# PE ordering for the split last output-projection tile and the token-major turns around it

A Trainium2 kernel in raw Bass, reviewed for correctness before it was run.

## The reference

~~~python
import math
import jax, jax.numpy as jnp
from jax import lax
import numpy as np
D_MODEL = 1024
BATCH = 1
SEQ = 512
DEPTH = 1
N_META = 16
BLOCK = 128
PAD = BLOCK - N_META
HEAD_DIM = 64
N_HEADS_A = 8
N_KV_A = 2
GROUP_A = N_HEADS_A // N_KV_A
WINDOW = 128
N_HEADS_B = 8
T5_BUCKETS = 32
T5_MAX_DIST = 128
PEER_HEADS = 8
PEER_NKEYS = 128
PEER_EXPERTS = PEER_NKEYS * PEER_NKEYS
PEER_DQ = 256
PEER_TOPK = 16
PEER_CHUNK = 128
LN_EPS = 1e-5
NEG = -1e30
DEEPNORM_ALPHA = (2 * DEPTH) ** 0.25
DEEPNORM_BETA = (8 * DEPTH) ** -0.25
FORGET_BIAS = 3.0
W_QA = N_HEADS_A * HEAD_DIM
W_KA = N_KV_A * HEAD_DIM
W_B = N_HEADS_B * HEAD_DIM
IN_SIZES = (W_QA, W_KA, W_KA, W_B, W_B, W_B, N_HEADS_B, D_MODEL, D_MODEL)
IN_VALUE_COLS = (False, False, True, False, False, True, False, False, False)
IN_COLS = W_QA + 2 * W_KA + 3 * W_B + N_HEADS_B + 2 * D_MODEL
kernel_name = 'hybrid_swa_fox_peer_block'
def layer_norm(x, g, b):
    xf = x.astype(jnp.float32)
    mu = jnp.mean(xf, axis=-1, keepdims=True)
    xc = xf - mu
    var = jnp.mean(xc * xc, axis=-1, keepdims=True)
    y = xc * lax.rsqrt(var + LN_EPS) * g.astype(jnp.float32) + b.astype(jnp.float32)
    return y.astype(x.dtype)
def t5_bucket(n):
    max_exact = T5_BUCKETS // 2
    nf = jnp.maximum(n, 1).astype(jnp.float32)
    large = max_exact + (jnp.log(nf / max_exact) / math.log(T5_MAX_DIST / max_exact)
                         * (T5_BUCKETS - max_exact)).astype(jnp.int32)
    large = jnp.minimum(large, T5_BUCKETS - 1)
    return jnp.where(n < max_exact, n, large)
def sliding_window_attention(q, k, v, sinks, rel_table):
    B, P = q.shape[0], q.shape[1]
    nb = P // BLOCK
    qb = q.reshape(B, nb, BLOCK, N_KV_A, GROUP_A, HEAD_DIM)
    kb = k.reshape(B, nb, BLOCK, N_KV_A, HEAD_DIM)
    vb = v.reshape(B, nb, BLOCK, N_KV_A, HEAD_DIM)
    def with_prev(t):
        prev = jnp.pad(t, ((0, 0), (1, 0), (0, 0), (0, 0), (0, 0)))[:, :-1]
        return jnp.concatenate([prev, t], axis=2)
    kk, vv = with_prev(kb), with_prev(vb)
    s = jnp.einsum('bnqhgd,bnkhd->bnhgqk', qb, kk).astype(jnp.float32) * (HEAD_DIM ** -0.5)
    qi = jnp.arange(BLOCK)[:, None] + BLOCK
    kj = jnp.arange(2 * BLOCK)[None, :]
    dist = qi - kj
    bias = rel_table[t5_bucket(jnp.maximum(dist, 0))]
    bias = bias.reshape(BLOCK, 2 * BLOCK, N_KV_A, GROUP_A).transpose(2, 3, 0, 1).astype(jnp.float32)
    kabs = jnp.arange(nb)[:, None] * BLOCK - BLOCK + kj
    valid = (dist >= 0) & (dist < WINDOW) & (kabs[:, None, :] >= PAD)
    s = jnp.where(valid[None, :, None, None], s + bias, NEG)
    sink = jnp.broadcast_to(
        sinks.reshape(N_KV_A, GROUP_A)[None, None, :, :, None, None].astype(jnp.float32),
        s.shape[:-1] + (1,))
    p = jax.nn.softmax(jnp.concatenate([s, sink], axis=-1), axis=-1)[..., :-1]
    o = jnp.einsum('bnhgqk,bnkhd->bnqhgd', p.astype(v.dtype), vv)
    return o.reshape(B, P, N_HEADS_A * HEAD_DIM)
def forgetting_attention(q, k, v, log_f):
    B, P = q.shape[0], q.shape[1]
    nb = P // BLOCK
    c = jnp.cumsum(log_f, axis=1).transpose(0, 2, 1)
    outs = []
    for n in range(nb):
        q0, q1 = n * BLOCK, (n + 1) * BLOCK
        s = jnp.einsum('bqhd,bkhd->bhqk', q[:, q0:q1], k[:, :q1]).astype(jnp.float32) * (HEAD_DIM ** -0.5)
        s = s + (c[:, :, q0:q1, None] - c[:, :, None, :q1])
        qidx = jnp.arange(q0, q1)[:, None]
        kidx = jnp.arange(q1)[None, :]
        valid = (kidx <= qidx) & (kidx >= PAD)
        p = jax.nn.softmax(jnp.where(valid, s, NEG), axis=-1)
        outs.append(jnp.einsum('bhqk,bkhd->bqhd', p.astype(v.dtype), v[:, :q1]))
    return jnp.concatenate(outs, axis=1).reshape(B, P, N_HEADS_B * HEAD_DIM)
def mixer_sublayer(h, w_in, b_in, sinks, rel_table, w_pa, w_pb, w_o):
    B, L, _ = h.shape
    z = h @ w_in + b_in
    offs = np.cumsum(IN_SIZES)[:-1].tolist()
    qa, ka, va, qb, kb, vb, fb, ga, gb = jnp.split(z, offs, axis=-1)
    def heads(t, n_heads):
        t = jnp.pad(t, ((0, 0), (PAD, 0), (0, 0)))
        return t.reshape(B, PAD + L, n_heads, HEAD_DIM)
    log_f = jnp.pad(jax.nn.log_sigmoid(fb.astype(jnp.float32)), ((0, 0), (PAD, 0), (0, 0)))
    oa = sliding_window_attention(heads(qa, N_HEADS_A), heads(ka, N_KV_A), heads(va, N_KV_A),
                                  sinks, rel_table)[:, PAD:]
    ob = forgetting_attention(heads(qb, N_HEADS_B), heads(kb, N_HEADS_B), heads(vb, N_HEADS_B),
                              log_f)[:, PAD:]
    merged = jax.nn.sigmoid(ga) * (oa @ w_pa) + jax.nn.sigmoid(gb) * (ob @ w_pb)
    return merged @ w_o
def peer_ffn(h, w_q, sub_keys, u, v):
    B, L, D = h.shape
    T = B * L
    n_chunks = -(-T // PEER_CHUNK)
    xt = jnp.pad(h.reshape(T, D), ((0, n_chunks * PEER_CHUNK - T), (0, 0))).reshape(n_chunks, PEER_CHUNK, D)
    K = PEER_TOPK
    def chunk(xc):
        q = (xc @ w_q).reshape(PEER_CHUNK, PEER_HEADS, 2, PEER_DQ // 2)
        sc = jnp.einsum('chpd,hpkd->chpk', q, sub_keys).astype(jnp.float32)
        top_s, top_i = lax.top_k(sc, K)
        cand = top_s[:, :, 0, :, None] + top_s[:, :, 1, None, :]
        best_s, best_flat = lax.top_k(cand.reshape(PEER_CHUNK, PEER_HEADS, K * K), K)
        ia = jnp.take_along_axis(top_i[:, :, 0], best_flat // K, axis=-1)
        ib = jnp.take_along_axis(top_i[:, :, 1], best_flat % K, axis=-1)
        expert = ia * PEER_NKEYS + ib
        g = jax.nn.softmax(best_s, axis=-1).astype(xc.dtype)
        u_sel = u[expert]
        v_sel = v[expert]
        a = jax.nn.gelu(jnp.einsum('cd,chkd->chk', xc, u_sel), approximate=False) * g
        return jnp.einsum('chk,chkd->cd', a, v_sel)
    out = lax.map(chunk, xt)
    return out.reshape(n_chunks * PEER_CHUNK, D)[:T].reshape(B, L, D)
def setup_inputs(seed: int = 0) -> dict:
    key = jax.random.key(seed)
    ks = jax.random.split(key, 24)
    f32 = jnp.float32
    D = D_MODEL
    beta = DEEPNORM_BETA
    nrm = lambda k, shape, s: jax.random.normal(k, shape, f32) * s
    x = nrm(ks[0], (BATCH, SEQ, D), 1.0)
    meta_tokens = nrm(ks[1], (N_META, D), 1.0)
    emb_ln_g = 1.0 + nrm(ks[2], (D,), 0.02)
    emb_ln_b = nrm(ks[3], (D,), 0.02)
    rel_bias = nrm(ks[4], (T5_BUCKETS, N_HEADS_A), 0.5)
    in_keys = jax.random.split(ks[5], len(IN_SIZES))
    w_in = jnp.concatenate(
        [nrm(kk, (DEPTH, D, n), D ** -0.5 * (beta if isv else 1.0))
         for kk, n, isv in zip(in_keys, IN_SIZES, IN_VALUE_COLS)], axis=-1)
    b_in = nrm(ks[6], (DEPTH, IN_COLS), 0.02)
    f0 = W_QA + 2 * W_KA + 3 * W_B
    b_in = b_in.at[:, f0:f0 + N_HEADS_B].add(FORGET_BIAS)
    attn_sinks = nrm(ks[7], (DEPTH, N_HEADS_A), 0.5)
    w_pa = nrm(ks[8], (DEPTH, W_QA, D), W_QA ** -0.5 * beta)
    w_pb = nrm(ks[9], (DEPTH, W_B, D), W_B ** -0.5 * beta)
    w_o = nrm(ks[10], (DEPTH, D, D), D ** -0.5 * beta)
    ln1_g = 1.0 + nrm(ks[11], (DEPTH, D), 0.02)
    ln1_b = nrm(ks[12], (DEPTH, D), 0.02)
    peer_wq = nrm(ks[13], (DEPTH, D, PEER_HEADS * PEER_DQ), D ** -0.5)
    peer_subkeys = nrm(ks[14], (DEPTH, PEER_HEADS, 2, PEER_NKEYS, PEER_DQ // 2), (PEER_DQ // 2) ** -0.5)
    peer_u = nrm(ks[15], (DEPTH, PEER_EXPERTS, D), D ** -0.5 * beta)
    peer_v = nrm(ks[16], (DEPTH, PEER_EXPERTS, D), beta)
    ln2_g = 1.0 + nrm(ks[17], (DEPTH, D), 0.02)
    ln2_b = nrm(ks[18], (DEPTH, D), 0.02)
    return {'x': x, 'meta_tokens': meta_tokens, 'emb_ln_g': emb_ln_g, 'emb_ln_b': emb_ln_b,
            'rel_bias': rel_bias, 'w_in': w_in, 'b_in': b_in, 'attn_sinks': attn_sinks,
            'w_pa': w_pa, 'w_pb': w_pb, 'w_o': w_o, 'ln1_g': ln1_g, 'ln1_b': ln1_b,
            'peer_wq': peer_wq, 'peer_subkeys': peer_subkeys, 'peer_u': peer_u, 'peer_v': peer_v,
            'ln2_g': ln2_g, 'ln2_b': ln2_b}
def reference(x, meta_tokens, emb_ln_g, emb_ln_b, rel_bias, w_in, b_in, attn_sinks, w_pa, w_pb, w_o,
              ln1_g, ln1_b, peer_wq, peer_subkeys, peer_u, peer_v, ln2_g, ln2_b):
    B = x.shape[0]
    meta = jnp.broadcast_to(meta_tokens[None].astype(x.dtype), (B, N_META, D_MODEL))
    h = layer_norm(jnp.concatenate([meta, x], axis=1), emb_ln_g, emb_ln_b)
    for l in range(DEPTH):
        y = mixer_sublayer(h, w_in[l], b_in[l], attn_sinks[l], rel_bias, w_pa[l], w_pb[l], w_o[l])
        h = layer_norm(DEEPNORM_ALPHA * h + y, ln1_g[l], ln1_b[l])
        y = peer_ffn(h, peer_wq[l], peer_subkeys[l], peer_u[l], peer_v[l])
        h = layer_norm(DEEPNORM_ALPHA * h + y, ln2_g[l], ln2_b[l])
    return h[:, N_META:]
_drawn_inputs = setup_inputs
def setup_inputs(seed=0):
    import zlib
    import numpy as np
    out = dict(_drawn_inputs(seed))
    spreads = {}
    factors = {'meta_tokens': 21.143,
     'rel_bias': 3.852,
     'attn_sinks': 64.0,
     'ln2_g': 8.243,
     'ln2_b': 8.334}
    for name, (base, spread) in spreads.items():
        noise = np.random.default_rng([zlib.crc32(name.encode()), seed]).standard_normal(out[name].shape)
        drawn = base * np.exp(spread * noise) if base else spread * noise
        out[name] = __import__('jax').numpy.asarray(drawn.astype(out[name].dtype))
    for name, factor in factors.items():
        out[name] = (out[name] * factor).astype(out[name].dtype)
    return out
~~~

## The kernel before

This version failed with a data race:

~~~text
PsumBankConflict: PSUM bank conflict (core 0): PE WRITE(psS) and the earlier DVE READ(psS) both use PSUM bank 0, partitions 0-31, and nothing orders them: the earlier instruction is DVE instruction #458 and engine PE is only synchronized with DVE instructions through #455. Two engines may not access one 2048-byte PSUM bank within the same 32-partition quadrant at the same time, reads included and whether or not their bytes overlap (here partitions 0-127 on DVE and 0-127 on PE): the bank is one single-ported RAM per partition and the hardware does not arbitrate. On trn2 the NEFF runs to completion and NRT reports TRAINIUM_NC_ERROR_TYPE_PSUM_COLLISION (NRT_EXEC_COMPLETED_WITH_ERR, code 1004), a colliding read can return corrupted data and a colliding Activation or DVE write is mostly dropped; measured for every pairing of a PE write, an Activation read or write and a DVE read or write in one block, clean across quadrants and across banks. Order the two with a semaphore wait, or put them on different banks. (neuron-cc's scheduler fences such pairs, in a pass concourse does not run; Tile serializes the accesses to each PSUM bank.)
[cut]
~~~

Parts that the change does not touch are left out, as marked.

~~~python
from contextlib import ExitStack
import numpy as np
import concourse.bass as bass
from concourse import mybir
P = 128
D = 1024
SEQ = 512
META = 16
COLS = SEQ + META
HALF = COLS // 2
KT = D // P
NBLK = SEQ // P
HEADS = 8
HD = 64
NKEYS = 128
TOPK = 16
BUCKETS = 32
EPS = 1e-5
ALPHA = 2.0 ** 0.25
NEG = -1e30
LOWEST = -3.0e38
GATE_SCALE = 2.0 ** 15
RING = 4
N_PROJ = 18
B_GATE = N_PROJ + 1
QUAD = 32
N_EARLY = 3
N_MERGE = 24
N_OUT = 8
N_PQ = 16
FIRST_MERGE = N_PROJ
N_GATE = 2 * KT - 1
SIDE_GATES = N_GATE - 2
FIRST_MIX = FIRST_MERGE + 2 * KT
FIRST_OUT = FIRST_MERGE + N_MERGE
FIRST_PQ = FIRST_OUT + N_OUT
FIRST_U = FIRST_PQ + N_PQ
FIRST_V = FIRST_U + NKEYS
UNITS = 2 * NBLK * HEADS
EXTRA = 16
PARTS = P // EXTRA
DENSE = SEQ - P - EXTRA
LAST = FIRST_V + NKEYS
PADDED = 64
CHUNK = 8
BATCHES = DENSE // CHUNK
STORED = 16
STORES = DENSE // STORED
STORE_PARTS = 4
VGROUP = 8
GATE_PARTS = 4
HALF_SEQ = 256
PART = -(-23 // GATE_PARTS)
GATHERS = 7
SLOTS = HEADS * TOPK
MORE = SLOTS // PARTS
COLUMNS = SLOTS + MORE
NEAR, FAR_COLS = 4, 4
CANDS = NEAR * TOPK + (TOPK - NEAR) * FAR_COLS
DECODE = [4, 16, 48, 84]
TURN = [None, 21, 57, 93]
BATCH_AT = [23 + 2 * b for b in range(16)] + [59 + 2 * b for b in range(16)] + [95 + b for b in range(14)]
LOW_BY_ACT = 32
GATE_AT = [at + (3 if b < LOW_BY_ACT else 2) for b, at in enumerate(BATCH_AT)]
SEARCHES = sorted([(FIRST_PQ + 4 + 2 * h, FIRST_PQ + 5 + 2 * h, 0, h) for h in range(HEADS)] +
# ... lines 66 to 68 left out
UNIT_FIRST = [first for first, _, _, _ in SEARCHES]
UNIT_SECOND = [second for _, second, _, _ in SEARCHES]
DOT, AXPY = 0, 1
HALF_SLOTS = SLOTS // 2
ITEMS = ([(DOT, j) for j in range(HALF_SLOTS)] +
# ... lines 74 to 78 left out
DOTS_DONE = [max(i + 1 for i, it in enumerate(ITEMS) if it == (DOT, j)) for j in range(COLUMNS)]
COEF = 16
FIRST_ROWS = 0
# ... lines 82 to 112 left out
AHEAD = 3
ITEMS_AT = [0]
# ... lines 115 to 120 left out
ALU = mybir.AluOpType
ACT = mybir.ActivationFunctionType
AX = mybir.AxisListType
C_ID, C_MASK, C_IOTA, C_IOTA16, C_EPS, C_ONE, C_SUM = 0, 128, 256, 384, 400, 401, 402
C_COLS = 402 + EXTRA
# ... lines 126 to 145 left out
def unit_of(u):
    window = u < UNITS // 2
    n, h = (u % (UNITS // 2)) // HEADS, u % HEADS
    tile, half = (h // 4 * 2 + h % 2, h // 2 % 2) if window else (h // 2, h % 2)
    return window, n, h, tile, half
def pieces_of(u):
    window, n, _, _, _ = unit_of(u)
# ... lines 153 to 158 left out
PAIRED = UNITS // 2
STEPS = [(u, u + 1) for u in range(0, PAIRED, 2)] + [(u,) for u in range(PAIRED, UNITS)]
N_STEPS = len(STEPS)
# ... lines 162 to 167 left out
TILES = [3] * 24 + [2] * 8 + [3, 3, 3, 3, 2, 2, 1, 2] + [2, 2, 1, 0, 2, 2, 2, 2]
# ... lines 169 to 179 left out
def build(nc, x, meta, consts, buckets, outside, norm_cols, b_cols, rel_bias, sinks, w_forget, w_proj, w_merge, w_out,
          w_pq, subkeys, u_exp, v_exp, u_rows, norm_rows, out):
    ctx = ExitStack()
    with ctx:
        def sem(name):
            return ctx.enter_context(nc.semaphore(name))
        def place(stack, **specs):
            return [stack.enter_context(nc.sbuf_tensor(n, s, t)) for n, (s, t) in specs.items()]
# ... lines 188 to 267 left out
        psS = ctx.enter_context(nc.psum_tensor("psS", [P, 2, 2 * SEQ], F32))
        psT = ctx.enter_context(nc.psum_tensor("psT", [P, 2 * SEQ], F32))
        psO = ctx.enter_context(nc.psum_tensor("psO", [P, 2, SEQ], F32))
# ... lines 271 to 280 left out
        w_dram = nc.dram_tensor("w_dram", [P, HEADS, 3 * P], F32).ap()
        c_dram = nc.dram_tensor("c_dram", [HEADS, COLS], F32).ap()
        sc_dram = nc.dram_tensor("sc_dram", [NBLK, P, 2 * HEADS * NKEYS], F32).ap()
        gelu_dram = nc.dram_tensor("gelu_dram", [NKEYS, P, DENSE], F32).ap()
        gates_dram = nc.dram_tensor("gates_dram", [NKEYS // VGROUP, P, STORES, VGROUP * STORED], F32).ap()
        idx_dram = nc.dram_tensor("idx_dram", [EXTRA, SLOTS], U32).ap()
        g_dram = nc.dram_tensor("g_dram", [EXTRA, SLOTS], F32).ap()
# ... lines 288 to 305 left out
        out_half = sem("out_half")
        r_done, h_done = sem("r_done"), sem("h_done")
        r_turned, r_stats_done, var1_done, std1_done = sem("r_turned"), sem("r_stats_done"), sem("var1_done"), sem("std1_done")
        rs1_done, unit_dve, unit_act, unit_turned = (
# ... lines 310 to 370 left out
        def gate_input(v):
            half = N_GATE // 2
            return early_gates[:, v, :] if v < half else late_gates[:, v - half, :]
        def exp_count(s):
            return sum(2 if unit_of(u)[0] else 1 for step in STEPS[:s + 1] for u in step)
# ... lines 376 to 433 left out
        def _(pool):
# ... lines 435 to 445 left out
            pool.dma_start(ckB[:, :, :].rearrange("p h c -> p (h c)"),
                           c_dram.rearrange("h c -> (h c)").partition_broadcast(P)).then_inc(ck_in, 16)
            pool.wait_ge(r_done, N_OUT + 1)
            pool.dma_start(sk_raw[:, :, :], subkeys).then_inc(keys_in, 16)
            for q in range(N_PQ):
# ... lines 451 to 471 left out
        def _(act):
# ... lines 473 to 519 left out
            for s in range(N_STEPS + 4):
                if s < N_STEPS:
# ... lines 522 to 524 left out
                    for u, first in placed(s):
                        window, n, h, tile, half = unit_of(u)
                        if window:
                            nc.scalar.activation(sexp[:, u:u + 1], snk[:, 0, h:h + 1], ACT.Exp,
# ... lines 529 to 706 left out
        def _(dve):
            own = Chain(dve, dve_step)
            V = nc.vector
# ... lines 710 to 794 left out
            for s in range(N_STEPS + 5):
# ... lines 796 to 807 left out
                if s < N_STEPS:
                    u, count = STEPS[s][0], len(STEPS[s])
                    window, n, h, tile, half = unit_of(u)
                    L = width_of(u)
                    S = psS[:, s % 2, 0:count * L].rearrange("p (g k) -> p g k", g=count)
# ... lines 813 to 880 left out
            for m in range(KT):
# ... lines 882 to 889 left out
                V.scalar_tensor_tensor(acc[:, m, :], acc[:, m, :], ALPHA, psS[:, m % 2, 0:SEQ],
                                       ALU.mult, ALU.add).then_inc(r_done, 1)
            dve.wait_ge(out_half, 1)
            V.scalar_tensor_tensor(acc[:, KT - 1, 0:HALF_SEQ], acc[:, KT - 1, 0:HALF_SEQ], ALPHA, banks[2][:, 0:HALF_SEQ],
                                   ALU.mult, ALU.add).then_inc(r_done, 1)
            dve.wait_ge(r_stats_done, 3)
            dve.wait_ge(r_turned, 4)
            last_stats((0, 1))
            dve.wait_ge(slab_used, FIRST_OUT + KT)
            V.scalar_tensor_tensor(acc[:, KT - 1, HALF_SEQ:], acc[:, KT - 1, HALF_SEQ:], ALPHA, banks[0][:, 0:HALF_SEQ],
                                   ALU.mult, ALU.add).then_inc(r_done, 1)
            dve.wait_ge(r_turned, 5)
            last_stats((2, 3))
# ... lines 903 to 993 left out
            def decode(t, p):
# ... lines 995 to 1004 left out
                own.link(V.tensor_tensor(twos, twos, toph[:, p, :, :].unsqueeze(2).to_broadcast(
                    [P, SLOTS, TOPK // 2, 2]), ALU.mult))
                for half in (8, 4, 2):
                    own.link(V.tensor_tensor(eq[:, :, 0:half, :], eq[:, :, 0:half, :], eq[:, :, half:2 * half, :], ALU.add))
                ins = V.tensor_tensor(heads_of(keys[:, p, :]), eq[:, :, 0, :], eq[:, :, 1, :], ALU.add)
                if p == 0:
# ... lines 1011 to 1206 left out
        def _(pe):
# ... lines 1208 to 1223 left out
                        pe.wait_ge(xT_done, k - 1)
                    for t in range(NBLK):
                        if k == 0 and t < NBLK - 1:
                            pe.wait_ge(norm_done, t + 2)
                        elif k == 0:
                            pe.wait_ge(norm_act, 1)
                        turn(psS[:, k % 2, t * P:(t + 1) * P], xin[:, t, k * P:(k + 1) * P], ident)
                    if k == 0:
                        pe.wait_ge(norm_act, 2)
                    turn(psS[:, k % 2, SEQ:COLS], xin[0:META, NBLK, k * P:(k + 1) * P],
                         ident[0:META, 0:META]).then_inc(turned, 1)
                if k >= 1:
                    j = k - 1
                    pe.wait_ge(xT_done, k)
                    if j == 0:
                        pe.wait_ge(w_f_in, 16)
                    each = COLS * QUAD // P
                    for b in range(P // QUAD):
                        last = mm(psT[b * QUAD:b * QUAD + HEADS, 0:each], w_f[:, j * HEADS:(j + 1) * HEADS],
                                  xT[:, j % 2, b * each:(b + 1) * each], start=j == 0, stop=j == KT - 1)
                    last.then_inc(forget_mm, 1)
                    pe.wait_ge(hT_lo_done, k)
                    for n in range(N_EARLY):
                        if j == 0:
                            pe.wait_ge(lo_done, n + 1)
                        last = slab(n, n, banks[5 + n], tokens, tokens_lo, [(j, j)], ends=(j == 0, j == KT - 1))
                        if j == KT - 1:
                            last.then_inc(slab_used, 1)
            pe.wait_ge(xT_done, KT)
            for n in range(N_EARLY, N_PROJ):
                pe.wait_ge(lo_done, n + 1)
                if n >= N_EARLY + 2:
                    pe.wait_ge(evacuated, n - 1)
                if n == N_EARLY + 2:
                    pe.wait_ge(bias_in, 64)
                    mm(psO[0:HEADS, 0, 0:3 * P], relb[:, :], buck[:, :], start=True, stop=True).then_inc(w_mm, 1)
                if 1 <= n + 1 <= 4 or 7 <= n + 1 <= 10:
                    last = slab(n, n % RING, psS[:, n % 2, 0:SEQ], tokens, tokens_lo, all_k)
                else:
                    for b in range(2):
                        half = slice(b * HALF, (b + 1) * HALF)
                        last = slab(n, n % RING, psS[:, n % 2, b * SEQ:b * SEQ + HALF], lambda k: hT_hi[:, k, half],
                                    lambda k: hT_lo[:, k, half], all_k)
                last.then_inc(slab_used, 1)
                if n == 6:
                    pe.wait_ge(c_done, 1)
                    for b in range(NBLK):
                        last = turn(psO[:, 1, b * HEADS:(b + 1) * HEADS], logf[:, 5, b * P:(b + 1) * P],
                                    ident[0:HEADS, 0:HEADS])
                    last.then_inc(c_turned, 1)
            pe.wait_ge(evacuated, N_PROJ - 1)
            for b in range(NBLK + 1):
                if 2 <= b < NBLK:
                    pe.wait_ge(v_ready, b - 1)
                for f in range(5):
                    if b == 0 and f == 4:
                        pe.wait_ge(evacuated, N_PROJ)
                    if b < NBLK:
                        last = turn(psS[:, b % 2, f * P:(f + 1) * P], vT[:, f, b * P:(b + 1) * P], ident)
                    else:
                        last = turn(psT[0:META, f * P:(f + 1) * P], vT[:, f, SEQ:COLS], ident)
                last.then_inc(v_turned, 1)
            def key_runs(u):
                runs = []
                for c, width, b in pieces_of(u):
                    k = 0 if b is None else META + b * P
                    if runs and runs[-1][2] == k:
                        runs[-1] = (*runs[-1][:2], k + width)
                    else:
                        runs.append((c, k, k + width))
                c, k0, k1 = runs[-1]
                if c + k1 - k0 > SEQ:
                    runs[-1:] = [(c, k0, k0 + SEQ - c), (SEQ, k0 + SEQ - c, k1)]
                return runs
            def gate_tile(done):
                v, k = done // KT, done % KT
                if k == 0:
                    pe.wait_ge(lo_done, FIRST_MERGE + v + 1)
                    if v >= 2:
                        pe.wait_ge(gate_in_done, v - 1)
                    if v >= SIDE_GATES:
                        pe.wait_ge(o_hi_done, 2 * NBLK - 2 + v - SIDE_GATES)
                        pe.wait_ge(o_lo_done, 2 * NBLK - 2 + v - SIDE_GATES)
                last = slab(FIRST_MERGE + v, (FIRST_MERGE + v) % RING, gate_bank(v), tokens, tokens_lo,
                            [(k, k)], ends=(k == 0, k == KT - 1))
                if k == KT - 1:
                    last.then_inc(slab_used, 1)
            def value_places(s):
                blocks = sum(b is not None for _, _, b in pieces_of(STEPS[s][0]))
                return [(u, s, i * P * blocks, i) for i, u in enumerate(STEPS[s])]
            def values_of(parts):
                pieces = pieces_of(parts[0][0])
                for a, (_, _, b) in enumerate(pieces):
                    ends = dict(start=a == 0, stop=a == len(pieces) - 1)
                    for u, s, first, at_meta in parts:
                        window, n, h, tile, half = unit_of(u)
                        w = u // HEADS
                        if w >= 2 and h == 0 and a == 0:
                            pe.wait_ge(o_hi_done, w - 1)
                            pe.wait_ge(o_lo_done, w - 1)
                            if w == 2 * NBLK - 1:
                                pe.wait_ge(gate_in_done, SIDE_GATES + 1)
                        f = half * HD if window else P + h * HD
                        dst = psO[HD * half:HD * half + HD, w % 2, tile * P:(tile + 1) * P]
                        if b is None:
                            slot, at = meta_slot(s, at_meta)
                            last = mm(dst, vM[:, f:f + HD], pM[:, slot, at, :], **ends)
                        else:
                            at = first + P * sum(c is not None for _, _, c in pieces[:a])
                            last = mm(dst, vN[:, b, f:f + HD], pT[:, s % 3, at:at + P], **ends)
                        if a == len(pieces) - 1 and u == STEPS[s][-1]:
                            last.then_inc(pv_mm, 1)
            for s in range(-1, N_STEPS + 2):
                r = s + 1
                if r < N_STEPS:
                    if r >= 2:
                        pe.wait_ge(exp_done, exp_count(r - 2))
                    else:
                        pe.wait_ge(v_ready, NBLK - 1 + r)
                    for u, first in placed(r):
                        window, n, h, tile, half = unit_of(u)
                        rows = slice(HD * half, HD * half + HD)
                        if width_of(u) > SEQ:
                            pe.wait_ge(gate_in_done, SIDE_GATES - r % 2)
                        q = (qaT if window else qbT)[rows, tile, n * P:(n + 1) * P]
                        for c, k0, k1 in key_runs(u):
                            k = kaT[rows, k0:k1] if window else kbT[rows, tile, k0:k1]
                            last = mm(psS[:, r % 2, first + c:first + c + k1 - k0], q, k, start=True, stop=True)
                    last.then_inc(s_mm, 1)
                for done in range(tiles_before(max(s, 0)), tiles_before(s + 1)):
                    gate_tile(done)
                if 1 <= s <= N_STEPS:
                    pe.wait_ge(p_done, s)
                    if s == 1:
                        pe.wait_ge(v_ready, NBLK + 1)
                    if s >= 2:
                        pe.wait_ge(pT_done, s - 1)
                        pe.wait_ge(pM_done, max(1, meta_count(s - 2)))
                    at = at_meta = 0
                    for _, c, width, b in pieces_at(s - 1):
                        src = pexp[:, (s - 1) % 2, c:c + width]
                        if b is None:
                            last = turn(psT[0:META, SEQ + at_meta:SEQ + at_meta + P], src, ident)
                            at_meta += P
                        else:
                            last = turn(psT[:, at:at + P], src, ident)
                            at += P
                    last.then_inc(p_turned, 1)
                if s == N_STEPS:
                    n = FIRST_MERGE + N_GATE
                    pe.wait_ge(lo_done, n + 1)
                    slab(n, n % RING, psS[:, 1, SEQ:], tokens, tokens_lo, all_k[:2], ends=(True, False))
                if s >= 2:
                    pe.wait_ge(pT_done, s - 1)
                    pe.wait_ge(pM_done, max(1, meta_count(s - 2)))
                    if not paired_step(s - 2):
                        for place in value_places(s - 2):
                            values_of([place])
                    elif s % 2 == 1:
                        for first, second in zip(value_places(s - 3), value_places(s - 2)):
                            values_of([first, second])
            n = FIRST_MERGE + N_GATE
            slab(n, n % RING, psS[:, 1, SEQ:], tokens, tokens_lo, all_k[2:], ends=(False, True)).then_inc(slab_used, 1)
            pe.wait_ge(o_lo_done, 2 * NBLK)
            for m in range(KT):
                n = FIRST_MIX + m
                pe.wait_ge(lo_done, n + 1)
                if m == 1:
                    pe.wait_ge(gate_in_done, N_GATE)
                if m >= 2:
                    pe.wait_ge(mix_done, m - 1)
                for e in range(2):
                    last = slab(n, n % RING, banks[4 + 2 * (m % 2) + e], lambda k: oT_hi[:, e, k, :],
                                lambda k: oT_lo[:, e, k, :], [(4 * e + k, k) for k in range(4)])
                last.then_inc(slab_used, 1)
            def turn_sum(k, tiles=range(NBLK), more=0):
                pe.wait_ge(r_done, k + 1 + more)
                for t in tiles:
                    last = turn(sum_cols(k, t), acc[:, k, t * P:(t + 1) * P], ident)
                if k % 2 == 1:
                    last.then_inc(r_turned, 1)
            pe.wait_ge(gate_done, 2 * KT)
            for m in range(N_OUT - 1):
                n = FIRST_OUT + m
                pe.wait_ge(lo_done, n + 1)
                if m >= 2:
                    pe.wait_ge(r_done, m - 1)
                for k in range(KT):
                    if m == 0:
                        pe.wait_ge(m_lo_done, k + 1)
                    last = slab(n, n % RING, psS[:, m % 2, 0:SEQ], lambda k: m_hi[:, k, :], lambda k: m_lo[:, k, :],
                                [(k, k)], ends=(k == 0, k == KT - 1))
                last.then_inc(slab_used, 1)
                if m >= 1:
                    turn_sum(m - 1)
            n = FIRST_OUT + KT - 1
            pe.wait_ge(lo_done, n + 1)
            pe.wait_ge(r_done, KT - 2)
            for half in range(2):
                cols = slice(half * HALF_SEQ, (half + 1) * HALF_SEQ)
                for k in range(KT):
                    if half == 1 and k == KT // 2:
                        turn_sum(KT - 2, (0, 1))
                        turn_sum(KT - 1, (0, 1))
                    last = slab(n, n % RING, banks[0 if half else 2][:, 0:HALF_SEQ], lambda k: m_hi[:, k, cols], lambda k: m_lo[:, k, cols],
                                [(k, k)], ends=(k == 0, k == KT - 1))
                last.then_inc(slab_used if half else out_half, 1)
            pe.wait_ge(r_done, KT + 1)
            turn_sum(KT - 2, (2, 3))
            turn_sum(KT - 1, (2, 3), 1)
            def turn_unit(k):
                pe.wait_ge(unit_dve, (2, 2, 6, 6, 8, 8, 12, 16)[k])
                pe.wait_ge(unit_act, 4 if k >= 4 else 2)
                if k >= 3:
                    pe.wait_ge(h_done, k - 2)
                for t in range(NBLK):
                    last = turn(unit_bank(k)[:, t * P:(t + 1) * P], r_tok[:, t, k * P:(k + 1) * P], ident)
                last.then_inc(unit_turned, 1)
            for k in range(3):
                turn_unit(k)
            pe.wait_ge(unit_dve, 8)
            pe.wait_ge(unit_act, 4)
            for q in range(3):
                pe.wait_ge(lo_done, FIRST_PQ + q + 1)
            for k in range(KT):
                pe.wait_ge(hT_lo_done, KT + k + 1)
                for q in range(3):
                    n = FIRST_PQ + q
                    last = slab(n, n % RING, pq_bank(q), tokens, tokens_lo, [(k, k)], ends=(k == 0, k == KT - 1))
                    if k == KT - 1:
                        last.then_inc(slab_used, 1)
                if k + 3 < KT:
                    turn_unit(k + 3)
            for q in range(3, N_PQ + 1):
                if q < N_PQ:
                    n = FIRST_PQ + q
                    pe.wait_ge(lo_done, n + 1)
                    if q >= 4:
                        pe.wait_ge(pq_lo_done, q - 1 if q >= 6 else q - 3)
                    slab(n, n % RING, pq_bank(q), tokens, tokens_lo, all_k).then_inc(slab_used, 1)
                for c in ((0, 1) if q == 3 else (2, 3) if q == 4 else (q - 1,)):
                    pe.wait_ge(sk_done, 1)
                    pe.wait_ge(pq_lo_done, c + 1)
                    if c >= 4:
                        pe.wait_ge(sc_done, c - 3)
                    for t in range(NBLK):
                        toks = slice(t * P, (t + 1) * P)
                        last = split_product(banks[4 + c % 4][:, toks], pq_hi[:, c % 2, toks], pq_lo[:, c % 2, toks],
                                             sk_hi[:, c, :], sk_lo[:, c, :], True, True)
                    last.then_inc(sc_mm, 1)
            def dense(k):
                return hT_hi[:, k, P:P + DENSE]
            def dense_lo(k):
                return hT_lo[:, k, P:P + DENSE]
            def gate_matrices(b):
                r = b % 2
                pe.wait_ge(hot_done, b + 1)
                pe.wait_ge(hot_lo_done, b + 1)
                if b >= 2:
                    pe.wait_ge(G_act, b - 1)
                for c in range(CHUNK):
                    dst = banks[4 + 2 * r + c // 4][:, (c % 4) * P:(c % 4 + 1) * P]
                    q, s = c // 2, c % 2
                    mm(dst, hotAB[:, r, q, :, s], hotG_hi[:, r, q, :, s], start=True, stop=False)
                    last = mm(dst, hotAB[:, r, q, :, s], hotG_lo[:, r, q, :, s], start=False, stop=True)
                last.then_inc(G_mm, 1)
            def turn_keys(t):
                pe.wait_ge(g_done, t)
                pe.wait_ge(row_done, 1)
                if t > 1:
                    pe.wait_ge(G_act, (t - 1) * (P // CHUNK))
                turn(banks[4][:, 0:P], keys[:, 0, :], ident)
                turn(banks[4][:, P:2 * P], keys[:, 1, :], ident)
                turn(banks[5][:, 0:P], best[:, t % 2, :], ident).then_inc(idx_turned, 1)
            batch = 0
            for s in range(NKEYS):
                n = FIRST_U + s
                pe.wait_ge(lo_done, n + 1)
                if s >= RING:
                    pe.wait_ge(gelu_done, s - RING + 1)
                for ks in (all_k[:KT // 2], all_k[KT // 2:]):
                    last = slab(n, n % RING, banks[s % RING][:, 0:DENSE], dense, dense_lo, ks,
                                ends=(ks[0][0] == 0, ks[-1][0] == KT - 1))
                    if s - 1 in TURN and ks[0][0] == 0:
                        turn_keys(TURN.index(s - 1))
                last.then_inc(slab_used, 1)
                if s == FIRST_ROWS:
                    pe.wait_ge(sc_done, N_PQ)
                    for k in range(KT):
                        turn(wide[2][:, k * P:(k + 1) * P], acc[:, k, 0:P], ident)
                    for k in range(KT):
                        if k == 0:
                            pe.wait_ge(repeated, 1)
                        last = mm(wide[3][:, k * P:(k + 1) * P], y_more[:, k * P:(k + 1) * P], ident, start=True, stop=True)
                    last.then_inc(row_turned, 1)
                if s in GATE_AT:
                    gate_matrices(batch)
                    batch += 1
            def expert_values(v, m):
                bank, n = out_bank(m), FIRST_V + v
                if v == 0:
                    if bank >= RING:
                        pe.wait_ge(G_act, BATCHES)
                    else:
                        pe.wait_ge(gelu_done, NKEYS - RING + bank + 1)
                wh, wl = slab_parts(n % RING, m)
                return split_product(banks[bank][:, 0:DENSE], wh, wl, act_hi[:, v % RING, :], act_lo[:, v % RING, :],
                                     v == 0, v == NKEYS - 1)
            def turn_result(k):
                pe.wait_ge(y_added, max(k + 1, 5 if k < KT // 2 else 6))
                for t in range(1, NBLK):
                    last = turn(wide[(t + 1) % NBLK][:, k * P:(k + 1) * P], acc[:, k, t * P:(t + 1) * P], ident)
                return last
            for v in range(NKEYS - 2):
                pe.wait_ge(lo_done, FIRST_V + v + 1)
                pe.wait_ge(alo_done, v + 1)
                for m in range(KT):
                    last = expert_values(v, m)
                last.then_inc(slab_used, 1)
            pe.wait_ge(lo_done, LAST)
            pe.wait_ge(alo_done, NKEYS)
            for m in range(KT):
                for v in (NKEYS - 2, NKEYS - 1):
                    expert_values(v, m)
                if m == 0:
                    pe.wait_ge(item_done, len(ITEMS))
                mm(banks[out_bank(m)][:, DENSE:SEQ - P], y_more[:, m * P:(m + 1) * P],
                   cst[:, C_SUM:C_SUM + EXTRA], start=True, stop=True).then_inc(v_mm, 1)
                if m == 5:
                    for k in range(KT // 2):
                        last = turn_result(k)
                    last.then_inc(out_turned, 1)
            for k in range(KT // 2, KT):
                last = turn_result(k)
            last.then_inc(out_turned, 1)
def constants():
    c = np.zeros((P, C_COLS), np.float32)
    c[:, C_ID:C_ID + P] = np.eye(P)
    c[:, C_MASK:C_MASK + P] = np.where(np.arange(P)[None, :] > np.arange(P)[:, None], NEG, 0.0)
    c[:, C_IOTA:C_IOTA + P] = np.arange(P)
    c[:, C_IOTA16:C_IOTA16 + TOPK] = np.arange(TOPK)
    c[:, C_EPS] = EPS
    c[:, C_ONE] = 1.0
    c[np.arange(P), C_SUM + np.arange(P) // PARTS] = 1.0
    dist = 2 * P - 1 - np.arange(3 * P)
    inside = (dist >= 0) & (dist < P)
    d = np.clip(dist, 1, P - 1).astype(np.float32)
    exact = BUCKETS // 2
    large = exact + (np.log(d / exact) / np.log(P / exact) * (BUCKETS - exact)).astype(np.int32)
    bucket = np.where(dist < exact, np.clip(dist, 0, P), np.minimum(large, BUCKETS - 1))
    hot = ((np.arange(BUCKETS)[:, None] == bucket[None, :]) & inside[None, :]).astype(np.float32)
    outside = np.repeat(np.where(inside, 0.0, NEG)[None, :], HEADS, axis=0).astype(np.float32)
    return c, hot, outside
def tiles(w):
    k, f = w.shape
    return w.reshape(k // P, P, f // P, P).transpose(2, 1, 0, 3)
def kernel(x, meta_tokens, emb_ln_g, emb_ln_b, rel_bias, w_in, b_in, attn_sinks, w_pa, w_pb, w_o,
           ln1_g, ln1_b, peer_wq, peer_subkeys, peer_u, peer_v, ln2_g, ln2_b):
    import concourse.bacc as bacc
    from concourse.bass_utils import run_bass_kernel_spmd
    a = {k: np.asarray(v) for k, v in dict(
        x=x, meta=meta_tokens, eg=emb_ln_g, eb=emb_ln_b, rel=rel_bias, w_in=w_in, b_in=b_in, sinks=attn_sinks, w_pa=w_pa,
        w_pb=w_pb, w_o=w_o, g1=ln1_g, b1=ln1_b, wq=peer_wq, sk=peer_subkeys, u=peer_u, v=peer_v, g2=ln2_g,
        b2=ln2_b).items()}
    order = [h + 4 * s for h in range(4) for s in range(2)]
    slid = [2 * g + 4 * s + i for g in range(2) for s in range(2) for i in range(2)]
    qa, ka, va, qb, kb, vb = 0, 512, 640, 768, 1280, 1792
    fb = vb + 512
    ga = fb + HEADS
    gb = ga + D
    win = a["w_in"][0]
    pick = np.concatenate([np.arange(fb, fb + QUAD)] * (P // QUAD) + [np.arange(qa + h * HD, qa + (h + 1) * HD) for h in order] +
                          [np.arange(ka, ka + 2 * P), np.arange(qb, fb)])
    w_proj = tiles(win[:, pick])
    both = np.stack([tiles(win[:, ga:ga + D]), tiles(win[:, gb:gb + D]),
                     np.concatenate([tiles(a["w_pa"][0].reshape(HEADS, HD, D)[order].reshape(512, D)),
                                     tiles(a["w_pb"][0])], axis=2)], axis=1)
    w_merge = np.concatenate([both[:, :2].reshape(2 * KT, P, D), both[:, 2].reshape(KT, P, D)])
    bias = a["b_in"][0]
    b_cols = np.concatenate([bias[pick], bias[ga:ga + 2 * D]]).reshape(-1, P).T
    norm_cols = np.stack([a[n].reshape(KT, P) for n in ("eg", "eb", "g1", "b1")]).reshape(-1, P).T
    cst, hot, outside = constants()
    ins = {
        "x": a["x"][0], "meta": a["meta"], "consts": cst, "buckets": hot, "outside": outside, "norm_cols": norm_cols,
        "b_cols": b_cols, "rel_bias": a["rel"][:, slid], "sinks": a["sinks"][0][slid],
        "w_forget": w_proj[0].reshape(P, KT, P)[:, :, :HEADS].reshape(P, KT * HEADS),
        "w_proj": w_proj[1:].reshape(N_PROJ, P, D), "w_merge": w_merge,
        "w_out": tiles(a["w_o"][0]).reshape(N_OUT, P, D), "w_pq": tiles(a["wq"][0]).reshape(N_PQ, P, D),
        "subkeys": a["sk"][0].reshape(2 * HEADS, NKEYS, P).transpose(2, 0, 1),
        "u_exp": a["u"][0].reshape(NKEYS, NKEYS, KT, P).transpose(1, 3, 2, 0).reshape(NKEYS, P, D),
        "v_exp": a["v"][0].reshape(NKEYS, NKEYS, D).transpose(1, 0, 2),
        "u_rows": a["u"][0].reshape(NKEYS, NKEYS, D).transpose(1, 0, 2).reshape(NKEYS * NKEYS, D),
        "norm_rows": np.stack([a["g2"][0], a["b2"][0]]),
    }
    nc = bacc.Bacc("TRN2", target_bir_lowering=False, num_devices=1)
    arrays, args = {}, []
    for name, v in ins.items():
        v = np.ascontiguousarray(v)
        arrays[f"in_{name}"] = v
        args.append(nc.dram_tensor(f"in_{name}", v.shape, mybir.dt.from_np(v.dtype), kind="ExternalInput").ap())
    out = nc.dram_tensor("out_0", (SEQ, D), F32, kind="ExternalOutput").ap()
# ... lines 1625 to 1628 left out
~~~

## The change

The last of the eight output-projection tiles is computed in two halves of 256 tokens, in two PSUM banks, so that DVE can add the residual to the first half while PE works on the second. Midway through the second half PE turns the finished sums of the first two token tiles, so that their layer-norm statistics can start early. The change makes PE wait for `r_done` to reach `KT - 1` before the second half enters bank 0, so that DVE has finished reading tile 6 there.

~~~diff
--- before.py
+++ after.py
@@ -1420,8 +1420,10 @@
             pe.wait_ge(lo_done, n + 1)
             pe.wait_ge(r_done, KT - 2)
             for half in range(2):
                 cols = slice(half * HALF_SEQ, (half + 1) * HALF_SEQ)
+                if half == 1:
+                    pe.wait_ge(r_done, KT - 1)
                 for k in range(KT):
                     if half == 1 and k == KT // 2:
                         turn_sum(KT - 2, (0, 1))
                         turn_sum(KT - 1, (0, 1))
~~~

## The check

The check is the build for the chip, then a run in the instruction-level simulator with its race detector on. The run must end, and the outputs must be finite and agree with the reference within bounds. The ways it can end:

A. it passes
B. a data race: two accesses to the same memory (SBUF, PSUM or DRAM) that nothing orders, a PSUM bank conflict among them
C. a semaphore race: a wait that different increments can meet, or an increment or clear that is not ordered with a wait and can change what the wait sees
D. deadlock or hang: instructions wait on each other for ever, whether the build finds the cycle, the simulator stops, or the run times out
E. NaN or inf turns up in an output or on the way
F. wrong values: finite, but they differ from the reference by more than the check allows
G. a read of memory that was never written or still holds another tile's data, or an access out of bounds
H. the build refuses the kernel: no space, an operand or instruction that the hardware rules do not allow, or a check of the builder such as low-precision accumulation
I. the chip stops the program with an error

## The review, before the run

**The reported pair.** `psS` holds 8 KiB per partition, so it is banks 0 to 3, taking `banks[i]` as bank i. `psS[:, m % 2, 0:SEQ]` is then bank 0 for even `m` and bank 2 for odd `m`. Tile 6 is written to bank 0, and DVE reads it in the `scalar_tensor_tensor` that raises `r_done` to 7. Half 1 of tile 7 writes `banks[0][:, 0:HALF_SEQ]`. Before the change PE had only `pe.wait_ge(r_done, KT - 2)`, which is 6 and covers tile 5. The new `pe.wait_ge(r_done, KT - 1)` is 7, exactly the read that was missing. Half 0 goes to bank 2, last read for tile 5, and 6 is enough there.

**Counts.** `r_done` gets seven increments from tiles 0 to 6, assuming the partly hidden loop stops there. The two halves add one each, for a total of 9. That agrees with `pe.wait_ge(r_done, KT + 1)` and with Pool's `N_OUT + 1`. `r_turned` gets 3 from k = 1, 3, 5, then 4 and 5 from the split turns, which matches the DVE waits.

**Deadlock.** The seventh increment needs tile 6's `slab_used`, issued before half 0. The eighth needs `out_half`, issued before the new wait. DVE's wait on `r_turned` 4 needs PE turns that need `r_done` 8, which DVE has already signalled by then. No cycle is visible.

**Least trusted place: the turns inside half 1.** At `k == KT // 2`, PE calls `turn_sum(KT - 2, (0, 1))`, which waits for `r_done >= 7`. The new line has already supplied that value. DVE's read of half 0 in bank 2 raises `r_done` to 8, so this first turn is not ordered after that read. Only the next call, `turn_sum(KT - 1, (0, 1))`, waits for 8.

`sum_cols` is not shown, so its banks have to be counted:
- Each k takes 4 × 128 fp32 columns, one full bank's worth.
- Tiles k = 0 to 5 are turned with no PE wait on the last readers of the sums, so they need six banks.
- The projection slabs alternate between banks 0 and 2, which leaves exactly 1, 3, 4, 5, 6 and 7.
- Later code agrees. Three `unit_bank`s become usable as `unit_dve` and `unit_act` rise, and three `pq_bank`s once `unit_dve` is 8 and `unit_act` is 4, which looks like six sum banks being freed.

The sums of k = 6 and 7 are therefore left with banks 0 and 2:
- In bank 2, the turn of k = 6 is a PE write against DVE's half-0 read of the same bank and quadrants, unordered at `r_done` 7.
- In bank 0, the turn falls inside half 1's open accumulation. `last_stats((0, 1))` would then read that bank while PE writes k = 4 to 7.

The Trainium skill's "PSUM — Partial Sum Buffer" page says a PE write and a DVE read in one bank and quadrant collide even on disjoint columns. Using spare columns would not help.

The later pair has an explicit `pe.wait_ge(r_done, KT + 1)` before `turn_sum(KT - 2, (2, 3))`, as if that turn enters a bank DVE has just read. The `(0, 1)` pair has no matching `pe.wait_ge(r_done, KT)`. A hidden order could free another bank, but no visible line shows one.

**Checked and found safe.**
- After `r_done` 9, DVE has passed `last_stats((0, 1))` and both half reads, so the `(2, 3)` turns are ordered.
- The weight slab stays in ring slot `n % RING` until half 1 increments `slab_used`; `out_half` does not release it.
- The two DVE additions cover columns 0:256 and 256:512 of `acc[:, KT - 1]` once each.
- `start` and `stop` are set per half, in separate banks.
- Values, shapes and dtypes are untouched by a wait.

Chances: A 0.31, B 0.60, C 0.01, D 0.02, E 0.01, F 0.03, G 0.01, H 0.01, I 0.00

Forecast: B

## The result

The version failed with a data race.

~~~text
PsumBankConflict: PSUM bank conflict (core 0): DVE READ(psS) and the earlier PE WRITE(psS) both use PSUM bank 2, partitions 0-31, and nothing orders them: the earlier instruction is PE instruction #2004 and engine DVE is only synchronized with PE instructions through #1990. Two engines may not access one 2048-byte PSUM bank within the same 32-partition quadrant at the same time, reads included and whether or not their bytes overlap (here partitions 0-127 on PE and 0-127 on DVE): the bank is one single-ported RAM per partition and the hardware does not arbitrate. On trn2 the NEFF runs to completion and NRT reports TRAINIUM_NC_ERROR_TYPE_PSUM_COLLISION (NRT_EXEC_COMPLETED_WITH_ERR, code 1004), a colliding read can return corrupted data and a colliding Activation or DVE write is mostly dropped; measured for every pairing of a PE write, an Activation read or write and a DVE read or write in one block, clean across quadrants and across banks. Order the two with a semaphore wait, or put them on different banks. (neuron-cc's scheduler fences such pairs, in a pass concourse does not run; Tile serializes the accesses to each PSUM bank.)
Prior Instruction I-13222 :  PE Matmult out=[dt.float32@psS_set+1280:[[2048, 128], [1, 128]]] in=[dt.float32@cst_set:[[418, 128], [1, 128]], dt.float32@acc_set+3200:[[4096, 128], [1, 128]]] start_tensor_calc=True stop_tensor_calc=True is_transpose=True tile_size=(128, 128) tile_position=(0, 0) 
Current Instruction I-6665 : DVE TensorScalarPtr wait:S[out_half]>=1 out=[dt.float32@acc_set+3584:[[4096, 128], [1, 256]]] in=[dt.float32@acc_set+3584:[[4096, 128], [1, 256]], 1.189207115002721, dt.float32@psS_set+1024:[[2048, 128], [1, 256]]] op0=AluOpType.mult reverse0=False op1=AluOpType.add reverse1=False apply_transpose=False is_tensor_scalar_addr=False is_scalar_tensor_tensor=True is_tensor_tensor_scan=False negate_second_output=False  update:S[r_done]++1
~~~

## The repair

A later version passed the same check. Against the failing version:

~~~diff
--- before.py
+++ after.py
@@ -1419,18 +1419,19 @@
             n = FIRST_OUT + KT - 1
             pe.wait_ge(lo_done, n + 1)
             pe.wait_ge(r_done, KT - 2)
             for half in range(2):
                 cols = slice(half * HALF_SEQ, (half + 1) * HALF_SEQ)
                 if half == 1:
                     pe.wait_ge(r_done, KT - 1)
                 for k in range(KT):
                     if half == 1 and k == KT // 2:
+                        pe.wait_ge(r_done, KT)
                         turn_sum(KT - 2, (0, 1))
                         turn_sum(KT - 1, (0, 1))
                     last = slab(n, n % RING, banks[0 if half else 2][:, 0:HALF_SEQ], lambda k: m_hi[:, k, cols], lambda k: m_lo[:, k, cols],
                                 [(k, k)], ends=(k == 0, k == KT - 1))
                 last.then_inc(slab_used if half else out_half, 1)
             pe.wait_ge(r_done, KT + 1)
             turn_sum(KT - 2, (2, 3))
             turn_sum(KT - 1, (2, 3), 1)
             def turn_unit(k):
~~~

## Why

**Where the accesses lie.** A bank holds 2048 bytes, or 512 fp32 columns. The DVE operand `psS_set+1024`, 256 wide, is bank 2, columns 0 to 255. The PE output `psS_set+1280`, 128 wide, is bank 2, columns 256 to 383. Their bytes do not overlap, but the bank and all four quadrants are the same.

**Which lines.** The DVE instruction waits on `out_half` and writes `acc_set+3584`, which is 7 × 512. It is the addition for the first half of tile 7, reading `banks[2][:, 0:HALF_SEQ]`. The PE instruction is a transpose of `acc_set+3200`, which is 6 × 512 + 128: k = 6, token tile 1. So far only `turn_sum(KT - 2, (0, 1))`, called at `k == KT // 2` of half 1, reads that block.

**Why nothing orders them.**
- DVE waits for `out_half` to be 1. The last matmul of half 0 raises it, before half 1 begins, so DVE knows nothing of PE's later work. The message puts that knowledge at #1990.
- The turn is #2004, 14 instructions later. Three matmuls in each of the trips k = 0 to 3 and two turns would make 14, but `slab` is not printed, so this is only consistent.
- In the other direction, the turn waits for `r_done` at `k + 1 + more` = 7. Tiles 0 to 6 raise it to 7. The bank 2 read is the instruction that raises it to 8, so at 7 PE may write while the read is pending.
- The next call, `turn_sum(KT - 1, (0, 1))`, waits for 8 and would have been ordered. It stands after the offending turn.

**The change under review.** `pe.wait_ge(r_done, KT - 1)` orders half 1's first write to bank 0 after DVE's read of tile 6. That answers the earlier bank 0 report. It cannot help here, because the turn already waited for the same 7. Neither the turn nor the DVE addition was touched, so the gap was in the earlier version too, whose reported failure was the bank 0 pair.

**The repair.** Its only new line, `pe.wait_ge(r_done, KT)`, raises the requirement to 8 before either turn. The eighth increment is attached to the very read that conflicted, so PE writes only after it completes. This removes the race itself and does not merely satisfy the checker; the repaired version passed. It creates no cycle: the eighth increment needs `out_half`, which PE issues earlier, and DVE's wait for `r_turned` 4 comes after that addition. The waits inside the two `(0, 1)` calls become redundant. PE would have stopped for 8 at the second call anyway, so only the first call's turns are held back. The `KT - 1` wait stays, for bank 0.

**What stays open.** `sum_cols` is not printed, so it is not shown where token tile 0 of k = 6 is turned to, nor whether it also shared bank 2. The message shows one pair. It also does not say how far apart in time the two accesses would be. Putting the `KT - 1` turns first would also put both calls behind 8, but the last of those turns raises `r_turned` to 4, so DVE could start `last_stats((0, 1))` before the `KT - 2` turns are done; swapping the calls alone is therefore no repair.

## On a chip

It can do harm on a chip: the PSUM page of the Trainium skill and the tool message say that a PE write and a DVE read in one bank and quadrant, even at disjoint columns, raise a PSUM_COLLISION (status 1004) and can give the read wrong data when they coincide. Nothing shown tells whether these two would overlap in time on a given run; the code only fails to prevent it.

## The review in hindsight

The forecast was right, and it named the place. The deciding step was the comparison of two semaphore values: `turn_sum(KT - 2, (0, 1))` waits for 7, while "DVE's read of half 0 in bank 2 raises `r_done` to 8, so this first turn is not ordered after that read". The review also noticed that the `(2, 3)` pair has its own wait and that the `(0, 1)` pair "has no matching `pe.wait_ge(r_done, KT)`", which is the line the repair added. Its remark that spare columns would not help fits the message, where the columns are disjoint.

The bank count led to the right bank for the block in the message, but its layout does not hold in full. It treats each k as filling one bank and leaves k = 6 and 7 with banks 0 and 2. With token tiles at steps of 128 from the bank's start, tile 1 would be at 1152; the message has 1280, so the layout of k = 6 is different.

The second suspicion, a turn in bank 0 inside half 1's open accumulation, is not borne out. The repair leaves the turns in the middle of half 1, and that version passed both the race detector and the value check. A turn in bank 0 with its start flag set would, by the PSUM page's rule, have cleared the open group's bits.

## What to carry to other kernels

When a conflict in one PSUM bank has been fixed with a wait, list every other write that follows in that stretch of code and compare its wait value with the increment carried by the last read of the bank it enters. One report names one pair, and a neighbouring pair can be one increment short in the same way. Work per bank and quadrant, since disjoint columns do not separate a PE write from a DVE read. Pay special attention to helper calls with computed wait values placed in the middle of another accumulation.
